# Ordering of the HGRN2 stage's output-weighing step on the Vector engine against the other users of its PSUM output bank

A Trainium2 kernel in raw Bass, reviewed for correctness before it was run.

## The reference

~~~python
import jax, jax.numpy as jnp
from jax import lax
import numpy as np
D_MODEL = 2048
BATCH = 1
SEQ = 512
DEPTH = 1
NORM_EPS = 1e-6
SSD_D_INNER = D_MODEL
SSD_HEAD_DIM = 64
SSD_N_HEADS = SSD_D_INNER // SSD_HEAD_DIM
SSD_D_STATE = 128
SSD_N_GROUPS = 8
SSD_CONV_WIDTH = 4
SSD_CONV_DIM = SSD_D_INNER + 2 * SSD_N_GROUPS * SSD_D_STATE
SSD_CHUNK = 128
HG_D = D_MODEL
HG_N_HEADS = 16
HG_K_DIM = HG_D // HG_N_HEADS
HG_V_DIM = HG_D // HG_N_HEADS
HG_KEY_TOTAL = HG_N_HEADS * HG_K_DIM
HG_VAL_TOTAL = HG_N_HEADS * HG_V_DIM
HG_CHUNK = 64
PEER_HEADS = 8
PEER_N_KEYS = 128
PEER_N_EXPERTS = PEER_N_KEYS * PEER_N_KEYS
PEER_TOPK = 16
PEER_D_QUERY = 256
PEER_D_HALF = PEER_D_QUERY // 2
PEER_TOKEN_BLOCK = 128
IN_SIZES = (SSD_D_INNER, SSD_CONV_DIM, SSD_N_HEADS, HG_KEY_TOTAL, HG_KEY_TOTAL, HG_VAL_TOTAL, HG_D, D_MODEL, D_MODEL)
IN_DIM = SSD_D_INNER + SSD_CONV_DIM + SSD_N_HEADS + 2 * HG_KEY_TOTAL + HG_VAL_TOTAL + HG_D + 2 * D_MODEL
kernel_name = 'hybrid_ssd_hgrn2_peer_block'
def _rms(x32):
    return x32 * lax.rsqrt(jnp.mean(jnp.square(x32), axis=-1, keepdims=True) + NORM_EPS)
def rmsnorm(x, w):
    return (_rms(x.astype(jnp.float32)) * w.astype(jnp.float32)).astype(x.dtype)
def group_rmsnorm(y32, w, groups):
    shp = y32.shape
    yg = _rms(y32.reshape(shp[:-1] + (groups, shp[-1] // groups)))
    return yg.reshape(shp) * w.astype(jnp.float32)
def causal_dwconv(u, w, b):
    k, ch = w.shape
    out = lax.conv_general_dilated(u, w[:, None, :], window_strides=(1,), padding=[(k - 1, 0)],
                                   dimension_numbers=('NWC', 'WIO', 'NWC'), feature_group_count=ch)
    return out + b
def segsum(a):
    t = a.shape[-1]
    aa = jnp.broadcast_to(a[..., :, None], a.shape + (t,))
    aa = jnp.where(jnp.tril(jnp.ones((t, t), dtype=bool), -1), aa, 0.0)
    cs = jnp.cumsum(aa, axis=-2)
    return jnp.where(jnp.tril(jnp.ones((t, t), dtype=bool), 0), cs, -jnp.inf)
def ssd_chunked(xdt, adt, bmat, cmat):
    b, l, h, p = xdt.shape
    g, n = bmat.shape[2], bmat.shape[3]
    r = h // g
    c, s = l // SSD_CHUNK, SSD_CHUNK
    xc = xdt.astype(jnp.float32).reshape(b, c, s, g, r, p)
    bc = bmat.astype(jnp.float32).reshape(b, c, s, g, n)
    cc = cmat.astype(jnp.float32).reshape(b, c, s, g, n)
    ac = adt.astype(jnp.float32).reshape(b, c, s, g, r).transpose(0, 3, 4, 1, 2)
    a_cum = jnp.cumsum(ac, axis=-1)
    lmat = jnp.exp(segsum(ac))
    cb = jnp.einsum('bclgn,bcsgn->bgcls', cc, bc)
    y_diag = jnp.einsum('bgrcls,bcsgrp->bclgrp', cb[:, :, None] * lmat, xc)
    decay_states = jnp.exp(a_cum[..., -1:] - a_cum)
    states = jnp.einsum('bcsgn,bgrcs,bcsgrp->bcgrpn', bc, decay_states, xc)
    states = jnp.concatenate([jnp.zeros_like(states[:, :1]), states], axis=1)
    chunk_decay = jnp.exp(segsum(jnp.pad(a_cum[..., -1], ((0, 0), (0, 0), (0, 0), (1, 0)))))
    states = jnp.einsum('bgrzc,bcgrpn->bzgrpn', chunk_decay, states)[:, :-1]
    y_off = jnp.einsum('bclgn,bcgrpn,bgrcl->bclgrp', cc, states, jnp.exp(a_cum))
    return (y_diag + y_off).reshape(b, l, h, p)
def hgrn2_chunked(q, k, v, log_f):
    b, l, h, dk = q.shape
    dv = v.shape[-1]
    c = l // HG_CHUNK
    def to_chunks(a):
        return a.astype(jnp.float32).reshape(b, c, HG_CHUNK, h, a.shape[-1]).transpose(1, 0, 3, 2, 4)
    causal = jnp.tril(jnp.ones((HG_CHUNK, HG_CHUNK), dtype=bool))[:, :, None]
    def step(state, inp):
        qc, kc, vc, gc = inp
        bcum = jnp.cumsum(gc, axis=2)
        diff = bcum[:, :, :, None, :] - bcum[:, :, None, :, :]
        decay = jnp.exp(jnp.where(causal, diff, -jnp.inf))
        scores = jnp.einsum('bhtk,bhsk,bhtsk->bhts', qc, kc, decay)
        o = (jnp.einsum('bhts,bhsv->bhtv', scores, vc)
             + jnp.einsum('bhtk,bhkv->bhtv', qc * jnp.exp(bcum), state))
        b_end = bcum[:, :, -1:, :]
        state = (jnp.exp(b_end[:, :, 0, :, None]) * state
                 + jnp.einsum('bhsk,bhsv->bhkv', kc * jnp.exp(b_end - bcum), vc))
        return state, o
    s0 = jnp.zeros((b, h, dk, dv), jnp.float32)
    _, o = lax.scan(step, s0, (to_chunks(q), to_chunks(k), to_chunks(v), to_chunks(log_f)))
    return o.transpose(1, 0, 3, 2, 4).reshape(b, l, h, dv)
def mixing_block(h, w_in, conv_w, conv_b, dt_bias, a_log, d_skip, ssd_norm_w, lb, hg_norm_w,
                 w_ssd_br, w_hg_br, w_out):
    bsz, seq, _ = h.shape
    f32 = jnp.float32
    split_at = [int(v) for v in np.cumsum(IN_SIZES)[:-1]]
    z, xbc, dt_raw, hq, hf, hi, hg, gate_s, gate_h = jnp.split(h @ w_in, split_at, axis=-1)
    xbc = jax.nn.silu(causal_dwconv(xbc, conv_w, conv_b))
    xs, bm, cm = jnp.split(xbc, [SSD_D_INNER, SSD_D_INNER + SSD_N_GROUPS * SSD_D_STATE], axis=-1)
    xs = xs.astype(f32).reshape(bsz, seq, SSD_N_HEADS, SSD_HEAD_DIM)
    bm = bm.reshape(bsz, seq, SSD_N_GROUPS, SSD_D_STATE)
    cm = cm.reshape(bsz, seq, SSD_N_GROUPS, SSD_D_STATE)
    dt = jax.nn.softplus(dt_raw.astype(f32) + dt_bias.astype(f32))
    a = -jnp.exp(a_log.astype(f32))
    y = ssd_chunked(xs * dt[..., None], a * dt, bm, cm) + d_skip.astype(f32)[:, None] * xs
    y = y.reshape(bsz, seq, SSD_D_INNER) * jax.nn.silu(z.astype(f32))
    y_ssd = group_rmsnorm(y, ssd_norm_w, SSD_N_GROUPS).astype(h.dtype)
    qh = jax.nn.silu(hq.astype(f32)).reshape(bsz, seq, HG_N_HEADS, HG_K_DIM)
    f = lb + (1.0 - lb) * jax.nn.sigmoid(hf.astype(f32))
    kh = (1.0 - f).reshape(bsz, seq, HG_N_HEADS, HG_K_DIM)
    log_f = jnp.log(f).reshape(bsz, seq, HG_N_HEADS, HG_K_DIM)
    vh = hi.reshape(bsz, seq, HG_N_HEADS, HG_V_DIM)
    o = hgrn2_chunked(qh, kh, vh, log_f)
    o = _rms(o) * hg_norm_w.astype(f32) * jax.nn.silu(hg.astype(f32).reshape(bsz, seq, HG_N_HEADS, HG_V_DIM))
    y_hg = o.reshape(bsz, seq, HG_D).astype(h.dtype)
    mix = jax.nn.sigmoid(gate_s) * (y_ssd @ w_ssd_br) + jax.nn.sigmoid(gate_h) * (y_hg @ w_hg_br)
    return mix @ w_out
def peer_ffn(h, w_q, sub_keys, u, v):
    bsz, seq, d = h.shape
    t = bsz * seq
    hf = h.reshape(t, d)
    q = (hf @ w_q).reshape(t, PEER_HEADS, 2, PEER_D_HALF)
    s = jnp.einsum('thpd,hpkd->thpk', q, sub_keys).astype(jnp.float32)
    s1, i1 = lax.top_k(s[:, :, 0], PEER_TOPK)
    s2, i2 = lax.top_k(s[:, :, 1], PEER_TOPK)
    kk = PEER_TOPK * PEER_TOPK
    cand_s = (s1[..., :, None] + s2[..., None, :]).reshape(t, PEER_HEADS, kk)
    cand_i = (i1[..., :, None] * PEER_N_KEYS + i2[..., None, :]).reshape(t, PEER_HEADS, kk)
    top_s, pos = lax.top_k(cand_s, PEER_TOPK)
    idx = jnp.take_along_axis(cand_i, pos, axis=-1)
    gate = jax.nn.softmax(top_s, axis=-1).astype(h.dtype)
    nb = t // PEER_TOKEN_BLOCK
    hk = PEER_HEADS * PEER_TOPK
    xb = hf.reshape(nb, PEER_TOKEN_BLOCK, d)
    ib = idx.reshape(nb, PEER_TOKEN_BLOCK, hk)
    gb = gate.reshape(nb, PEER_TOKEN_BLOCK, hk)
    def expert_block(args):
        xt, it, gt = args
        act = jax.nn.gelu(jnp.einsum('td,tkd->tk', xt, jnp.take(u, it, axis=0)), approximate=False)
        return jnp.einsum('tk,tkd->td', gt * act, jnp.take(v, it, axis=0))
    out = lax.map(expert_block, (xb, ib, gb))
    return out.reshape(bsz, seq, d)
def setup_inputs(seed: int = 0) -> dict:
    key = jax.random.key(seed)
    ks = jax.random.split(key, 24)
    f32 = jnp.float32
    nrm = lambda k, shp, sc: jax.random.normal(k, shp, f32) * sc
    dt0 = jnp.exp(jax.random.uniform(ks[5], (DEPTH, SSD_N_HEADS), f32, np.log(1e-3), np.log(1e-1)))
    return {
        'x': jax.random.normal(ks[0], (BATCH, SEQ, D_MODEL), f32),
        'norm_mix_w': 1.0 + nrm(ks[1], (DEPTH, D_MODEL), 0.02),
        'w_in': nrm(ks[2], (DEPTH, D_MODEL, IN_DIM), D_MODEL ** -0.5),
        'ssd_conv_w': nrm(ks[3], (DEPTH, SSD_CONV_WIDTH, SSD_CONV_DIM), SSD_CONV_WIDTH ** -0.5),
        'ssd_conv_b': nrm(ks[4], (DEPTH, SSD_CONV_DIM), 0.02),
        'ssd_dt_bias': dt0 + jnp.log(-jnp.expm1(-dt0)),
        'ssd_a_log': jnp.log(jax.random.uniform(ks[6], (DEPTH, SSD_N_HEADS), f32, 1.0, 16.0)),
        'ssd_d': 1.0 + nrm(ks[7], (DEPTH, SSD_N_HEADS), 0.1),
        'ssd_norm_w': 1.0 + nrm(ks[8], (DEPTH, SSD_D_INNER), 0.02),
        'hg_lb': nrm(ks[9], (DEPTH + 1, HG_KEY_TOTAL), 0.1),
        'hg_norm_w': 1.0 + nrm(ks[10], (DEPTH, HG_V_DIM), 0.02),
        'w_ssd_br': nrm(ks[11], (DEPTH, SSD_D_INNER, D_MODEL), SSD_D_INNER ** -0.5),
        'w_hg_br': nrm(ks[12], (DEPTH, HG_D, D_MODEL), HG_D ** -0.5),
        'w_out': nrm(ks[13], (DEPTH, D_MODEL, D_MODEL), D_MODEL ** -0.5),
        'norm_ffn_w': 1.0 + nrm(ks[14], (DEPTH, D_MODEL), 0.02),
        'peer_w_q': nrm(ks[15], (DEPTH, D_MODEL, PEER_HEADS * PEER_D_QUERY), D_MODEL ** -0.5),
        'peer_sub_keys': nrm(ks[16], (DEPTH, PEER_HEADS, 2, PEER_N_KEYS, PEER_D_HALF), PEER_D_HALF ** -0.5),
        'peer_u': nrm(ks[17], (DEPTH, PEER_N_EXPERTS, D_MODEL), D_MODEL ** -0.5),
        'peer_v': nrm(ks[18], (DEPTH, PEER_N_EXPERTS, D_MODEL), PEER_HEADS ** -0.5),
        'final_norm_w': 1.0 + nrm(ks[19], (D_MODEL,), 0.02),
    }
def reference(x, norm_mix_w, w_in, ssd_conv_w, ssd_conv_b, ssd_dt_bias, ssd_a_log, ssd_d, ssd_norm_w,
              hg_lb, hg_norm_w, w_ssd_br, w_hg_br, w_out, norm_ffn_w, peer_w_q, peer_sub_keys,
              peer_u, peer_v, final_norm_w):
    lb_all = jnp.cumsum(jax.nn.softmax(hg_lb.astype(jnp.float32), axis=0), axis=0)
    for layer in range(DEPTH):
        h = rmsnorm(x, norm_mix_w[layer])
        x = x + mixing_block(h, w_in[layer], ssd_conv_w[layer], ssd_conv_b[layer], ssd_dt_bias[layer],
                             ssd_a_log[layer], ssd_d[layer], ssd_norm_w[layer], lb_all[layer],
                             hg_norm_w[layer], w_ssd_br[layer], w_hg_br[layer], w_out[layer])
        h = rmsnorm(x, norm_ffn_w[layer])
        x = x + peer_ffn(h, peer_w_q[layer], peer_sub_keys[layer], peer_u[layer], peer_v[layer])
    return rmsnorm(x, final_norm_w)
_drawn_inputs = setup_inputs
def setup_inputs(seed=0):
    import zlib
    import numpy as np
    out = dict(_drawn_inputs(seed))
    spreads = {}
    factors = {'ssd_norm_w': 31.002,
     'hg_lb': 5.271,
     'hg_norm_w': 44.831,
     'final_norm_w': 24.684,
     'norm_ffn_w': 16.513}
    for name, (base, spread) in spreads.items():
        noise = np.random.default_rng([zlib.crc32(name.encode()), seed]).standard_normal(out[name].shape)
        drawn = base * np.exp(spread * noise) if base else spread * noise
        out[name] = __import__('jax').numpy.asarray(drawn.astype(out[name].dtype))
    for name, factor in factors.items():
        out[name] = (out[name] * factor).astype(out[name].dtype)
    return out
~~~

## The kernel before

This version failed with a data race:

~~~text
PsumBankConflict: PSUM bank conflict (core 0): DVE READ(hg_ps_o) and the earlier Activation READ(hg_ps_o) both use PSUM bank 4, partitions 0-31, and nothing orders them: the earlier instruction is Activation instruction #235 and engine DVE is only synchronized with Activation instructions through #234. Two engines may not access one 2048-byte PSUM bank within the same 32-partition quadrant at the same time, reads included and whether or not their bytes overlap (here partitions 0-127 on Activation and 0-127 on DVE): the bank is one single-ported RAM per partition and the hardware does not arbitrate. On trn2 the NEFF runs to completion and NRT reports TRAINIUM_NC_ERROR_TYPE_PSUM_COLLISION (NRT_EXEC_COMPLETED_WITH_ERR, code 1004), a colliding read can return corrupted data and a colliding Activation or DVE write is mostly dropped; measured for every pairing of a PE write, an Activation read or write and a DVE read or write in one block, clean across quadrants and across banks. Order the two with a semaphore wait, or put them on different banks. (neuron-cc's scheduler fences such pairs, in a pass concourse does not run; Tile serializes the accesses to each PSUM bank.)
Prior Instruction I-2974 : ACT Activation wait:S[hg_b_done]>=4 out=[dt.float32@sb_hg_o_sq_set:[[512, 128], [1, 512]]] in=[dt.float32@hg_ps_o_set:[[512, 128], [1, 512]], 0, 1, 0] func=ActivationFunctionType.Square  update:S[hg_squared]++1
[cut]
~~~

Parts that the change does not touch are left out, as marked.

~~~python
from contextlib import ExitStack, contextmanager
import numpy as np
import concourse.bass as bass
from concourse import mybir
F32 = mybir.dt.float32
F32R = mybir.dt.float32r
U32 = mybir.dt.uint32
ALU = mybir.AluOpType
ACT = mybir.ActivationFunctionType
AX_X = mybir.AxisListType.X
EXP_LN_SET = "natural_log_exp_and_others"
EXP_TANH_SET = "exp_and_others"
P = 128
T = 512
D = 2048
KT = D // P
CH = 128
NC = T // CH
EPS = 1e-6
SSD_GROUPS = 8
SSD_HEADS = 32
HPG = SSD_HEADS // SSD_GROUPS
HD = 64
SSD_TILES = 6
CONV = 4
HG_HEADS = 16
HG_TILES = 4
LEVELS = 7
HALVES = [CH >> (l + 1) for l in range(LEVELS)]
PEER_HEADS = 8
KEYS = 128
TOPK = 16
GT = 32
HK = PEER_HEADS * TOPK
PIECE = 4
OWN = CH
REST = T - OWN
NEG = -3.0e38
# ... lines 39 to 56 left out
def semaphores(nc, stage):
    with ExitStack() as ctx:
        made = []
        def sem(name):
            made.append(ctx.enter_context(nc.semaphore(f"{stage}_{name}")))
# ... lines 62 to 68 left out
class Ring:
    def __init__(self, nc, ctx):
        sb = lambda n, dt: ctx.enter_context(nc.sbuf_tensor(f"ring_{n}", [P, 2, D], dt))
        sem = lambda n: ctx.enter_context(nc.semaphore(f"ring_{n}"))
# ... lines 73 to 111 left out
def norm_stage(nc, name, src, weight, work, ones, eps, load=None, split=None, store=None, ring=None,
               first_tiles=None, keep=None, mean=None):
    with ExitStack() as ctx:
# ... lines 115 to 117 left out
        if mean is None:
            mean = ctx.enter_context(nc.psum_tensor(f"{name}_mean", [P, T], F32))
        rstd = ctx.enter_context(nc.sbuf_tensor(f"{name}_rstd", [P, T], F32))
        landed = [sem(f"landed{q}") for q in range(4)]
        squared, summed, rooted, scaled, high_done, stored, act_done = (
            sem(n) for n in ("squared", "summed", "rooted", "scaled", "high_done", "stored", "act_done"))
        normed_dve, normed_pool = sem("normed_dve"), sem("normed_pool")
        QUARTER = KT // 4
# ... lines 126 to 159 left out
        def _(act):
            nc.scalar.preload_act_table_set(EXP_LN_SET)
            if not summed_before:
                for q in range(4):
                    if load is not None:
                        act.wait_ge(landed[q], 16)
                    sl = slice(q * QUARTER, (q + 1) * QUARTER)
                    nc.scalar.activation(work[:, sl], src[:, sl], ACT.Square).then_inc(squared, 1)
                act.wait_ge(summed, 1)
            nc.scalar.activation(rstd[:], mean[:], ACT.Ln, bias=eps, scale=1.0 / D).then_inc(act_done, 1)
# ... lines 170 to 179 left out
        def _(pe):
            if ring is not None:
                nc.tensor.nop().then_inc(ring.used, 2)
            if not summed_before:
                for k in range(KT):
                    pe.wait_ge(squared, k // QUARTER + 1)
                    last = nc.tensor.matmul(mean[:], ones, work[:, k], start=(k == 0), stop=(k == KT - 1))
                last.then_inc(summed, 1)
        @block.vector
        def _(dve):
            for k in range(KT):
                if not summed_before:
                    dve.wait_ge(squared, k // QUARTER + 1)
                ins = nc.vector.tensor_scalar(scaled_in[:, k], src[:, k], weight[:, k:k + 1], None, ALU.mult)
            ins.then_inc(scaled, 1)
# ... lines 195 to 200 left out
def ssd_stage(nc, dram, ring, h, const, y_out, following):
    G = SSD_GROUPS
    with ExitStack() as ctx:
        sb = lambda n, s, dt=F32: ctx.enter_context(nc.sbuf_tensor(f"sb_ssd_{n}", s, dt))
        ps = lambda n, s: ctx.enter_context(nc.psum_tensor(f"ssd_{n}", s, F32))
# ... lines 206 to 261 left out
        mixed_ready = sem("mixed_ready")
        b_done = sem("b_done")
        state_ready = sem("state_ready")
        y_read = sem("y_read")
        gated = sem("gated")
        squared = sem("squared")
        summed = sem("summed")
        rooted = sem("rooted")
# ... lines 270 to 302 left out
        def _(act):
# ... lines 304 to 313 left out
            def body(u, proj, comp, fin):
                p, f = u - 1, u - 2
                for s in range(SSD_TILES):
                    if proj:
                        split_high(nc, act, ring, (s + 1) % 2, SSD_TILES * u + s + 1, 3 * u + (s + 1) // 2)
                    if s == 0 and fin:
                        act.wait_ge(gated, f + 1)
                        nc.scalar.activation(y_sq[:], y[:], ACT.Square).then_inc(squared, 1)
                    if proj:
                        if s < 4:
# ... lines 324 to 348 left out
        def _(pe):
# ... lines 350 to 376 left out
            def part_b(p, c):
# ... lines 378 to 390 left out
                if c < NC - 1:
                    last = nc.tensor.matmul(ps_state[:], b_tok[:, c], x_dec[:].rearrange("p h d -> p (h d)"),
                                            start=True, stop=True)
                last.then_inc(b_done, 1)
            def body(u, proj, comp, fin):
                p, f = u - 1, u - 2
                for s in range(SSD_TILES):
# ... lines 398 to 413 left out
                    if s == 1:
                        if fin:
                            pe.wait_ge(squared, f + 1)
                            pe.wait_ge(decayed, NC * f + NC + 1)
                            for t in range(2):
# ... lines 419 to 441 left out
        def _(dve):
# ... lines 443 to 502 left out
            def next_state(p, c):
                dve.wait_ge(b_done, NC * p + c + 1)
                new = ps_state[:].rearrange("p (h d) -> p h d", h=HPG)
                if c == 0:
# ... lines 507 to 524 left out
            def body(u, proj, comp, fin):
                p, f = u - 1, u - 2
                for s in range(SSD_TILES):
                    if s == 0:
                        if fin:
                            dve.wait_ge(b_done, NC * f + NC)
                            for t in range(2):
                                ins = v.scalar_tensor_tensor(y[:, t], act_in[:, t], d_col[:, ds(2 * f + t, 1)],
# ... lines 533 to 594 left out
def hg_stage(nc, dram, ring, h, const, y_out, following):
    H = HG_HEADS
    L7, L8, LK, LQ = LEVELS, LEVELS + 1, LEVELS + 2, LEVELS + 3
    with ExitStack() as ctx:
        sb = lambda n, s, dt=F32: ctx.enter_context(nc.sbuf_tensor(f"sb_hg_{n}", s, dt))
        ps = lambda n, s: ctx.enter_context(nc.psum_tensor(f"hg_{n}", s, F32))
# ... lines 601 to 644 left out
        probs_ready = sem("probs_ready")
        b_done = sem("b_done")
        state_ready = sem("state_ready")
        squared, summed, rooted = sem("squared"), sem("summed"), sem("rooted")
        o_weighed = sem("o_weighed")
        o_ready = sem("o_ready")
# ... lines 651 to 653 left out
        FIRST_EXP = 5
# ... lines 655 to 680 left out
        def _(act):
# ... lines 682 to 685 left out
            def body(u, proj, comp, fin):
# ... lines 687 to 717 left out
                if comp:
                    act.wait_ge(b_done, NC * p + NC)
                    nc.scalar.activation(o_sq[:], ps_o[:], ACT.Square).then_inc(squared, 1)
                if proj:
                    next_high(3)
# ... lines 723 to 733 left out
        @block.tensor
        def _(pe):
            def turn(dst, src):
                for c in range(NC):
                    last = nc.tensor.transpose(dst[:, c * P:(c + 1) * P], src[:, c * CH:(c + 1) * CH],
                                               const["ident"])
                last.then_inc(turned, 1)
            def part_a(p, c):
                pe.wait_ge(a_read, NC * p + c + 1)
                tok = slice(c * CH, (c + 1) * CH)
                for l in range(LEVELS):
                    nc.tensor.matmul(ps_lev[:, l], lev[:, l, tok], lev[:, l, tok], start=True, stop=True)
                nc.tensor.matmul(ps_lev[:, LEVELS], lev[:, LK, tok], lev[:, LQ, tok],
                                 start=True, stop=True).then_inc(a_done, 1)
            def part_b(p, c):
                tok = slice(c * CH, (c + 1) * CH)
                pe.wait_ge(probs_ready, NC * p + c + 1)
                if c == 0:
                    pe.wait_ge(o_weighed, p + 1)
                    pe.wait_ge(turned_read, 2 * p + 2)
                last = nc.tensor.matmul(ps_o[:, tok], v_tok[:, c], probs[:, c % 2], start=True, stop=(c == 0))
                if c > 0:
                    pe.wait_ge(state_ready, (NC - 1) * p + c)
                    last = nc.tensor.matmul(ps_o[:, tok], state[:], qe[:, tok], start=False, stop=True)
                if c < NC - 1:
                    last = nc.tensor.matmul(ps_state[:], k_tok[:, c], v_tok[:, c], start=True, stop=True)
                last.then_inc(b_done, 1)
            def body(u, proj, comp, fin):
                p, e = u - 1, u - 2
                def half(s, i):
                    n = HG_TILES * u + s
                    if not proj:
                        return
                    if i == 0:
                        pe.wait_ge(ring.low_ready, ring.base + n + 1)
                        pe.wait_ge(acc_read, n + 1)
                    last = product(nc, acc[s % 2][:], ring.high[:, s % 2], ring.low[:, s % 2], h[0], h[1],
                                   range(i * KT // 2, (i + 1) * KT // 2))
                    if i == 1:
                        last.then_inc(ring.used, 1)
                half(0, 0)
                if fin:
                    pe.wait_ge(squared, e + 1)
                    nc.tensor.matmul(ps_k[:], const["ones"], o_sq[:], start=True, stop=True).then_inc(summed, 1)
                if comp:
                    pe.wait_ge(lev_ready, p + 2)
                    turn(ps_v, v)
                    part_a(p, 0)
                half(0, 1)
                if comp:
                    pe.wait_ge(o_ready, p + 1)
                    turn(ps_k, lev[:, L8])
                    part_a(p, 1)
                half(1, 0)
                if comp:
                    part_b(p, 0)
                    part_a(p, 2)
                half(1, 1)
                if comp:
                    part_b(p, 1)
                    part_a(p, 3)
                half(2, 0)
                if comp:
                    part_b(p, 2)
                half(2, 1)
                if comp:
                    part_b(p, 3)
                half(3, 0)
                half(3, 1)
            body(0, True, False, False)
            body(1, True, True, False)
            with pe.Fori(2, H) as u:
                body(u, True, True, True)
            body(H, False, True, True)
            body(H + 1, False, False, True)
        @block.vector
        def _(dve):
            chain = Chain(dve, vec_done)
            vec = nc.vector
            vec.nop().then_inc(acc_read, 2)
            vec.nop().then_inc(a_read, 1)
            vec.nop().then_inc(o_weighed, 1)
            vec.nop().then_inc(o_ready, 1)
            vec.nop().then_inc(lev_ready, 1)
            vec.memset(eps4[:], 4.0 * EPS)
            dve.wait_ge(consts, 32)
            dve.wait_ge(o_stored, 16)
            chain.after(vec.tensor_scalar(norm_w[:], norm_w[:], 0.5, None, ALU.mult))
            chain.after(vec.tensor_tensor(lb_max[:], lb_in[:, 0], lb_in[:, 1], ALU.max))
            vec.tensor_tensor(lb_in[:], lb_in[:], lb_max[:].unsqueeze(1).to_broadcast([P, 2, KT]),
                              ALU.subtract).then_inc(lb_step, 1)
            dve.wait_ge(lb_step, 2)
            chain.after(vec.tensor_tensor(lb_max[:], lb_in[:, 0], lb_in[:, 1], ALU.add))
            chain.after(vec.reciprocal(lb_max[:], lb_max[:]))
            chain.after(vec.tensor_tensor(lb[:, 0], lb_in[:, 0], lb_max[:], ALU.mult))
            chain.after(vec.tensor_scalar(lb[:, 1], lb[:, 0], -1.0, 1.0, ALU.mult, ALU.add))
            def take_f(u):
                dve.wait_ge(f_exp, u + 1)
                vec.tensor_scalar(sg[:], f[:], 1.0, None, ALU.add).then_inc(acc_read, 1)
                dve.wait_ge(acc_read, HG_TILES * u + 3)
                chain.after(vec.reciprocal(sg[:], sg[:]))
                vec.tensor_scalar(f[:], sg[:], lb[:, 1, ds(u, 1)], lb[:, 0, ds(u, 1)],
                                  ALU.mult, ALU.add).then_inc(f_ready, 1)
                dve.wait_ge(f_ready, u + 1)
                chain.after(vec.tensor_scalar(k[:], f[:], -1.0, 1.0, ALU.mult, ALU.add))
            def sum_logs(u):
                dve.wait_ge(f_log, u + 1)
                for c in range(NC):
                    tok = slice(c * CH, (c + 1) * CH)
                    ins = vec.tensor_tensor_scan(b[:, tok], const["ones"][:, 0:CH], b[:, tok], 0.0,
                                                 ALU.mult, ALU.add)
                ins.then_inc(b_ready, 1)
            def twice_swish(dst, src, tanh_done, value, taken):
                dve.wait_ge(tanh_done, value)
                vec.scalar_tensor_tensor(dst[:], sg[:], 1.0, src[:], ALU.add, ALU.mult).then_inc(acc_read, 1)
                dve.wait_ge(acc_read, taken)
            def take_probs(p, c):
                dve.wait_ge(a_done, NC * p + c + 1)
                if c > 0:
                    dve.wait_ge(probs_ready, NC * p + c)
                vec.tensor_tensor(masked[:], ps_lev[:], mask[:], ALU.mult).then_inc(a_read, 1)
                dve.wait_ge(a_read, NC * p + c + 2)
                vec.tensor_reduce(probs[:, c % 2], masked[:].rearrange("p l t -> p t l"), AX_X,
                                  ALU.add).then_inc(probs_ready, 1)
            def next_state(p, c):
                dve.wait_ge(b_done, NC * p + c + 1)
                if c == 0:
                    vec.tensor_copy(state[:], ps_state[:]).then_inc(state_ready, 1)
                else:
                    vec.scalar_tensor_tensor(state[:], state[:], k_end[:, c:c + 1], ps_state[:],
                                             ALU.mult, ALU.add).then_inc(state_ready, 1)
            halves = lambda x, w: x.rearrange("p (n a w) -> p n a w", a=2, w=w)
            def exponents(u):
                dve.wait_ge(b_ready, u + 1)
                for l, w in enumerate(HALVES):
                    src, dst = halves(b[:], w), halves(lev[:, l], w)
                    ref = src[:, :, 0, w - 1:w].to_broadcast([P, T // (2 * w), w])
                    vec.tensor_tensor(dst[:, :, 1, :], src[:, :, 1, :], ref, ALU.subtract)
                    ins = vec.tensor_tensor(dst[:, :, 0, :], ref, src[:, :, 0, :], ALU.subtract)
                    if l == FIRST_EXP - 1:
                        ins.then_inc(lev_diff, 1)
                vec.tensor_copy(lev[:, L7], b[:])
                chunks = lambda x: x.rearrange("p (c t) -> p c t", c=NC)
                vec.tensor_tensor(chunks(lev[:, L8]), chunks(b[:])[:, :, CH - 1:CH].to_broadcast([P, NC, CH]),
                                  chunks(b[:]), ALU.subtract).then_inc(lev_diff, 1)
            def weigh(u, p, comp):
                for l, w in enumerate(HALVES):
                    if l == 0:
                        dve.wait_ge(lev_exp, 2 * u + 1)
                    if l == FIRST_EXP:
                        dve.wait_ge(lev_exp, 2 * u + 2)
                    dst = halves(lev[:, l], w)
                    vec.tensor_tensor(dst[:, :, 1, :], dst[:, :, 1, :], halves(q[:], w)[:, :, 1, :], ALU.mult)
                    vec.tensor_tensor(dst[:, :, 0, :], dst[:, :, 0, :], halves(k[:], w)[:, :, 0, :], ALU.mult)
                vec.tensor_copy(lev[:, LK], k[:])
                vec.tensor_copy(lev[:, LQ], q[:])
                if comp:
                    dve.wait_ge(b_done, NC * p + NC)
                vec.tensor_tensor(qe[:], lev[:, L7], q[:], ALU.mult)
                dve.wait_ge(k_end_ready, u + 1)
                vec.tensor_tensor(lev[:, L8], lev[:, L8], k[:], ALU.mult).then_inc(lev_ready, 1)
                dve.wait_ge(lev_ready, u + 2)
            def body(u, proj, comp, fin):
                p, e = u - 1, u - 2
                n = HG_TILES * u
                if comp:
                    dve.wait_ge(turned, 2 * p + 1)
                    vec.tensor_copy(v_tok[:].rearrange("p c v -> p (c v)"), ps_v[:]).then_inc(turned_read, 1)
                if fin:
                    dve.wait_ge(rooted, e + 1)
                    dve.wait_ge(o_weighed, e + 2)
                    vec.tensor_tensor(o_norm[:], o_norm[:], ps_k[:], ALU.mult).then_inc(o_ready, 1)
                if comp:
                    take_probs(p, 0)
                if proj:
                    take_f(u)
                if comp:
                    dve.wait_ge(turned, 2 * p + 2)
                    vec.tensor_copy(k_tok[:].rearrange("p c v -> p (c v)"), ps_k[:]).then_inc(turned_read, 1)
                    take_probs(p, 1)
                if proj:
                    sum_logs(u)
                if comp:
                    next_state(p, 0)
                    take_probs(p, 2)
                    next_state(p, 1)
                if proj:
                    twice_swish(q, acc[1], q_tanh, u + 1, n + 4)
                    if comp:
                        dve.wait_ge(a_done, NC * p + NC)
                    exponents(u)
                if comp:
                    take_probs(p, 3)
                    next_state(p, 2)
                if proj:
                    weigh(u, p, comp)
                    dve.wait_ge(ring.used, ring.base + n + 5)
                    vec.tensor_copy(v[:], acc[0][:]).then_inc(acc_read, 1)
                    dve.wait_ge(acc_read, n + 5)
                if comp:
                    dve.wait_ge(b_done, NC * p + NC)
                    dve.wait_ge(o_stored, 16 * p + 16)
                    if fin:
                        dve.wait_ge(o_ready, e + 2)
                    vec.scalar_tensor_tensor(o_norm[:], ps_o[:], norm_w[:, 0:1], og[:],
                                             ALU.mult, ALU.mult).then_inc(o_weighed, 1)
                    dve.wait_ge(o_weighed, p + 2)
                if proj:
                    twice_swish(og, acc[1], g_tanh, u + 1, n + 6)
            body(0, True, False, False)
            body(1, True, True, False)
            with dve.Fori(2, H) as u:
                chain.enter(u - 2, 2)
                body(u, True, True, True)
            chain.leave(H - 2)
            body(H, False, True, True)
            body(H + 1, False, False, True)
    ring.base += H * HG_TILES
def mix_stage(nc, name, w, ring, h, y_src, prior, dst, following):
    with ExitStack() as ctx:
        sb = lambda n, s, dt=F32: ctx.enter_context(nc.sbuf_tensor(f"sb_{name}_{n}", s, dt))
        ps = lambda n, s: ctx.enter_context(nc.psum_tensor(f"{name}_{n}", s, F32))
        sem = ctx.enter_context(semaphores(nc, name))
        y_raw = sb("y_raw", [P, 2, PIECE, T])
        y_high = sb("y_high", [P, KT, T], F32R)
        y_low = sb("y_low", [P, KT, T], F32R)
        half_tanh = sb("half_tanh", [P, T])
        gate = sb("gate", [P, T])
        mixed = sb("mixed", [P, T])
        before = sb("before", [P, T])
        acc = [ps(f"acc{i}", [P, T]) for i in range(2)]
        y_landed = [sem("y_landed0"), sem("y_landed1")]
        y_high_ready, y_low_ready = sem("y_high_ready"), sem("y_low_ready")
        gate_tanh, gate_ready = sem("gate_tanh"), sem("gate_ready")
        mixed_ready, stored, before_landed, vec_done = (
            sem("mixed_ready"), sem("stored"), sem("before_landed"), sem("vec_done"))
        block = ctx.enter_context(nc.Block())
        @block.sync
        def _(sp):
            for i in range(KT // PIECE):
                if i >= 2:
                    sp.wait_ge(y_low_ready, i - 1)
                sp.dma_start(y_raw[:, i % 2], y_src[i * PIECE:(i + 1) * PIECE].rearrange("k p t -> p k t")
                             ).then_inc(y_landed[i % 2], 16)
            def rest(n, load):
                if load:
                    for s in range(2):
                        load_tile(sp, ring, s, one(w[ds(2 * n + 2 + s, 1)]), 2 * n + 2 + s)
                if prior is not None:
                    sp.dma_start(before[:], one(prior[ds(n, 1)])).then_inc(before_landed, 16)
                sp.wait_ge(mixed_ready, n + 1)
                sp.dma_start(one(dst[ds(n, 1)]), mixed[:]).then_inc(stored, 16)
            with sp.Fori(0, KT - 1) as n:
                rest(n, True)
            load_ahead(sp, ring, 2 * KT, following)
            rest(KT - 1, False)
            sp.wait_ge(stored, 16 * KT)
        @block.gpsimd
        def _(pool):
            split_low_all(nc, pool, ring, 2 * KT)
        @block.scalar
        def _(act):
            split_high(nc, act, ring, 1, 1, 0)
            for i in range(KT // PIECE):
                act.wait_ge(y_landed[i % 2], 16 * (i // 2) + 16)
                nc.scalar.activation(y_high[:, i * PIECE:(i + 1) * PIECE], y_raw[:, i % 2],
                                     ACT.Copy).then_inc(y_high_ready, 1)
            def body(n):
                act.wait_ge(ring.used, ring.base + 2 * n + 3)
                act.wait_ge(gate_ready, n + 1)
                nc.scalar.activation(half_tanh[:], acc[0][:], ACT.Tanh, scale=0.5).then_inc(gate_tanh, 1)
                split_high(nc, act, ring, 0, 2 * n + 2, n + 1)
            with act.Fori(0, KT - 1) as n:
                body(n)
                split_high(nc, act, ring, 1, 2 * n + 3, n + 1)
            body(KT - 1)
        @block.tensor
        def _(pe):
            def body(n, first):
                pe.wait_ge(ring.low_ready, ring.base + 2 * n + 1)
                if not first:
                    pe.wait_ge(gate_tanh, n)
                product(nc, acc[0][:], ring.high[:, 0], ring.low[:, 0], h[0], h[1]).then_inc(ring.used, 1)
                pe.wait_ge(ring.low_ready, ring.base + 2 * n + 2)
                if not first:
                    pe.wait_ge(mixed_ready, n)
                product(nc, acc[1][:], ring.high[:, 1], ring.low[:, 1], y_high, y_low,
                        wait_piece=(lambda i: pe.wait_ge(y_low_ready, i)) if first else None).then_inc(ring.used, 1)
            body(0, True)
            with pe.Fori(1, KT) as n:
                body(n, False)
        @block.vector
        def _(dve):
            chain = Chain(dve, vec_done)
            nc.vector.nop().then_inc(gate_ready, 1)
            for i in range(KT // PIECE):
                dve.wait_ge(y_high_ready, i + 1)
                piece = slice(i * PIECE, (i + 1) * PIECE)
                nc.vector.tensor_tensor(y_low[:, piece], y_raw[:, i % 2], y_high[:, piece].bitcast(F32),
                                        ALU.subtract).then_inc(y_low_ready, 1)
            def body(n, first):
                dve.wait_ge(gate_tanh, n + 1)
                if not first:
                    dve.wait_ge(mixed_ready, n)
                nc.vector.tensor_scalar(gate[:], half_tanh[:], 1.0, 0.5, ALU.add, ALU.mult).then_inc(gate_ready, 1)
                dve.wait_ge(gate_ready, n + 2)
                dve.wait_ge(ring.used, ring.base + 2 * n + 4)
                if not first:
                    dve.wait_ge(stored, 16 * n)
                product_done = nc.vector.tensor_tensor(mixed[:], acc[1][:], gate[:], ALU.mult)
                if prior is None:
                    product_done.then_inc(mixed_ready, 1)
                else:
                    chain.after(product_done)
                    dve.wait_ge(before_landed, 16 * n + 16)
                    nc.vector.tensor_tensor(mixed[:], mixed[:], before[:], ALU.add).then_inc(mixed_ready, 1)
            body(0, True)
            with dve.Fori(1, KT) as n:
                chain.enter(n - 1, 0 if prior is None else 1)
                body(n, False)
    ring.base += 2 * KT
def out_stage(nc, dram, ring, m, mix, x_mid, mean, ones, following):
    with ExitStack() as ctx:
        sb = lambda n, s, dt=F32: ctx.enter_context(nc.sbuf_tensor(f"sb_out_{n}", s, dt))
        sem = ctx.enter_context(semaphores(nc, "out"))
        raw = sb("raw_mix", [P, 2, PIECE, T])
        m_high, m_low = m
        acc = [ctx.enter_context(nc.psum_tensor(f"out_acc{i}", [P, T], F32)) for i in range(2)]
        landed = [sem("mix_landed0"), sem("mix_landed1")]
        x_landed, m_high_ready, m_low_ready, added = (sem("x_landed"), sem("m_high_ready"),
                                                      sem("m_low_ready"), sem("added"))
        square = sb("square", [P, 2, T])
        squared = sem("squared")
        summed = sem("summed")
        w = dram["w_out"]
        block = ctx.enter_context(nc.Block())
        @block.sync
        def _(sp):
            for i in range(KT // PIECE):
                if i >= 2:
                    sp.wait_ge(m_low_ready, i - 1)
                sp.dma_start(raw[:, i % 2], mix[i * PIECE:(i + 1) * PIECE].rearrange("k p t -> p k t")
                             ).then_inc(landed[i % 2], 16)
            sp.dma_start(x_mid[:], dram["x_t"]).then_inc(x_landed, 16)
            with sp.Fori(1, KT // 2) as i:
                for s in range(2):
                    load_tile(sp, ring, s, one(w[ds(2 * i + s, 1)]), 2 * i + s)
            load_ahead(sp, ring, KT, following)
        @block.gpsimd
        def _(pool):
            split_low_all(nc, pool, ring, KT)
        @block.scalar
        def _(act):
            split_high(nc, act, ring, 1, 1, 0)
            for i in range(KT // PIECE):
                act.wait_ge(landed[i % 2], 16 * (i // 2) + 16)
                nc.scalar.activation(m_high[:, i * PIECE:(i + 1) * PIECE], raw[:, i % 2],
                                     ACT.Copy).then_inc(m_high_ready, 1)
            def square_of(n, slot):
                act.wait_ge(added, n + 3)
                act.wait_ge(summed, n + 1)
                nc.scalar.activation(square[:, slot], x_mid[:, ds(n, 1)].rearrange("p a t -> p (a t)"),
                                     ACT.Square).then_inc(squared, 1)
            split_high(nc, act, ring, 0, 2, 1)
            square_of(0, 0)
            with act.Fori(1, KT // 2) as i:
                for s in range(2):
                    split_high(nc, act, ring, 1 - s, 2 * i + (s + 1), i + s)
                    square_of(2 * i + (s - 1), 1 - s)
            square_of(KT - 1, 1)
        @block.tensor
        def _(pe):
            nc.tensor.nop().then_inc(summed, 2)
            def project(n, slot):
                pe.wait_ge(ring.low_ready, ring.base + n + 1)
                pe.wait_ge(added, n + 1)
                product(nc, acc[slot][:], ring.high[:, slot], ring.low[:, slot], m_high, m_low,
                        wait_piece=lambda j: pe.wait_ge(m_low_ready, j)).then_inc(ring.used, 1)
            def sum_squares(n, slot, start=False, stop=False):
                pe.wait_ge(squared, n + 1)
                nc.tensor.matmul(mean[:], ones, square[:, slot], start=start, stop=stop,
                                 skip_group_check=True).then_inc(summed, 1)
            project(0, 0)
            project(1, 1)
            sum_squares(0, 0, start=True)
            with pe.Fori(1, KT // 2) as i:
                for s in range(2):
                    project(2 * i + s, s)
                    sum_squares(2 * i + (s - 1), 1 - s)
            sum_squares(KT - 1, 1, stop=True)
        @block.vector
        def _(dve):
            nc.vector.nop().then_inc(added, 2)
            for i in range(KT // PIECE):
                dve.wait_ge(m_high_ready, i + 1)
                piece = slice(i * PIECE, (i + 1) * PIECE)
                nc.vector.tensor_tensor(m_low[:, piece], raw[:, i % 2], m_high[:, piece].bitcast(F32),
                                        ALU.subtract).then_inc(m_low_ready, 1)
            dve.wait_ge(x_landed, 16)
            with dve.Fori(0, KT // 2) as i:
                for s in range(2):
# ... lines 1135 to 1141 left out
def route_stage(nc, dram, ring, h, const, scratch, row_of, weight, following):
    with ExitStack() as ctx:
        sb = lambda n, s, dt=F32: ctx.enter_context(nc.sbuf_tensor(f"sb_rt_{n}", s, dt))
        ps = lambda n, s: ctx.enter_context(nc.psum_tensor(f"rt_{n}", s, F32))
        sem = ctx.enter_context(semaphores(nc, "rt"))
        HEADS = PEER_HEADS
        FIRST = 4 * HEADS
        BEFORE = 2 * HEADS
        PAIRS = (KEYS - BEFORE) // 2
        GROUP = 4
        BANKS = 4
        BLOCK_TURNS = GT // GROUP // BANKS
        GATE_PAIRS = REST // GROUP // BANKS
        BLOCKS = REST // GT
        FREE_PAIRS = 2
        SLOTS = 4
        GATE_TILES = 2 * GATE_PAIRS
        LATE = KEYS - BEFORE - 2 * FREE_PAIRS - GATE_TILES
# ... lines 1160 to 1483 left out
def output_stage(nc, dram, ring, x_mid, const, scratch, row_of, weight):
    with ExitStack() as ctx:
        sb = lambda n, s, dt=F32: ctx.enter_context(nc.sbuf_tensor(f"sb_op_{n}", s, dt))
        sem = ctx.enter_context(semaphores(nc, "op"))
        GROUP = 4
        N = KEYS // GROUP
        OUTS = 8
# ... lines 1491 to 1498 left out
        ps_out = [ctx.enter_context(nc.psum_tensor(f"op_out{i}", [P, T], F32)) for i in range(OUTS)]
# ... lines 1500 to 1641 left out
def peer_front(nc, dram, ring, h, const, vecs, mix, scratch, row_of, weight):
    with ExitStack() as tmp:
        x_mid = tmp.enter_context(nc.sbuf_tensor("x_mid_front", [P, KT, T], F32))
        mean = tmp.enter_context(nc.psum_tensor("mean_of_squares", [P, T], F32))
        out_stage(nc, dram, ring, h, mix, x_mid, mean, const["ones"], dram["w_query"])
        work = tmp.enter_context(nc.sbuf_tensor("ffn_work", [P, KT, T], F32))
# ... lines 1648 to 1651 left out
def peer_back(nc, dram, ring, const, vecs, scratch, row_of, weight, out):
    with ExitStack() as ctx:
        x_mid = ctx.enter_context(nc.sbuf_tensor("x_mid_back", [P, KT, T], F32))
        output_stage(nc, dram, ring, x_mid, const, scratch, row_of, weight)
        work = ctx.enter_context(nc.sbuf_tensor("final_work", [P, KT, T], F32))
        norm_stage(nc, "final", x_mid, vecs["final_norm_w"], work, const["ones"], const["eps"], store=out)
SHAPES = {
# ... lines 1659 to 1670 left out
def program(nc):
    dram = {n: nc.dram_tensor(n, s, F32, kind="ExternalInput").ap() for n, s in SHAPES.items()}
    out = nc.dram_tensor("out_t", [P, KT, T], F32, kind="ExternalOutput").ap()
    y_ssd = nc.dram_tensor("y_ssd", [KT, P, T], F32).ap()
    y_hg = nc.dram_tensor("y_hg", [KT, P, T], F32).ap()
    mix_s = nc.dram_tensor("mix_s", [KT, P, T], F32).ap()
    mix = nc.dram_tensor("mix", [KT, P, T], F32).ap()
    scratch = {n: nc.dram_tensor(n, s, F32).ap() for n, s in (
        ("gates", [REST // GT, P, KEYS, GT]), ("gelu", [KEYS, P, REST]), ("x_mid", [P, KT, T]))}
    with ExitStack() as ctx:
        sb = lambda n, s, dt=F32: ctx.enter_context(nc.sbuf_tensor(n, s, dt))
# ... lines 1682 to 1684 left out
        with ExitStack() as rings:
            ring = Ring(nc, rings)
            with ExitStack() as products:
                h = [products.enter_context(nc.sbuf_tensor(f"h_{n}", [P, KT, T], F32R)) for n in ("high", "low")]
                with ExitStack() as tmp:
                    x = tmp.enter_context(nc.sbuf_tensor("x", [P, KT, T], F32))
                    work = tmp.enter_context(nc.sbuf_tensor("x_work", [P, KT, T], F32))
# ... lines 1692 to 1699 left out
def load_constants(nc, ctx, dram):
    sb = lambda n, s: ctx.enter_context(nc.sbuf_tensor(n, s, F32))
# ... lines 1702 to 1704 left out
    landed = ctx.enter_context(nc.semaphore("c_landed"))
# ... lines 1706 to 1771 left out
~~~

## The change

In `hg_stage` both ScalarE and VectorE read the head output `ps_o` straight from PSUM: ScalarE squares it for the RMS norm, and VectorE multiplies it by the norm weight and the gate. The change makes VectorE start its read only after ScalarE's Square of the same head has signalled `squared`. The two reads of one PSUM bank then happen one after the other. ScalarE has itself waited for the last matmul of that head, so the `squared` wait also stands in for the `b_done` wait it replaces.

~~~diff
--- before.py
+++ after.py
@@ -930,9 +930,9 @@
                     dve.wait_ge(ring.used, ring.base + n + 5)
                     vec.tensor_copy(v[:], acc[0][:]).then_inc(acc_read, 1)
                     dve.wait_ge(acc_read, n + 5)
                 if comp:
-                    dve.wait_ge(b_done, NC * p + NC)
+                    dve.wait_ge(squared, p + 1)
                     dve.wait_ge(o_stored, 16 * p + 16)
                     if fin:
                         dve.wait_ge(o_ready, e + 2)
                     vec.scalar_tensor_tensor(o_norm[:], ps_o[:], norm_w[:, 0:1], og[:],
~~~

## The check

The check is the build for the chip, then a run in the instruction-level simulator with its race detector on. The run must end, and the outputs must be finite and agree with the reference within bounds. The ways it can end:

A. it passes
B. a data race: two accesses to the same memory (SBUF, PSUM or DRAM) that nothing orders, a PSUM bank conflict among them
C. a semaphore race: a wait that different increments can meet, or an increment or clear that is not ordered with a wait and can change what the wait sees
D. deadlock or hang: instructions wait on each other for ever, whether the build finds the cycle, the simulator stops, or the run times out
E. NaN or inf turns up in an output or on the way
F. wrong values: finite, but they differ from the reference by more than the check allows
G. a read of memory that was never written or still holds another tile's data, or an access out of bounds
H. the build refuses the kernel: no space, an operand or instruction that the hardware rules do not allow, or a check of the builder such as low-precision accumulation
I. the chip stops the program with an error

## The review, before the run

**The reported conflict.** `ps_o` is [128, 512] fp32, one whole bank. The Trainium skill's PSUM page says two engines may not touch one bank and quadrant at once, reads included. Before, ScalarE's Square and VectorE's `scalar_tensor_tensor(o_norm[:], ps_o[:], ...)` both started from `b_done >= NC*p + NC`. Now VectorE waits on `squared >= p + 1`, and that increment is attached to the Square itself, so it marks completion.

**Count of `squared`.** The visible increment is `.then_inc(squared, 1)`, once per `comp` trip on ScalarE. The `comp` trips are u = 1 to 16, so p = 0 to 15. After head p the value is p + 1, and VectorE waits for 1 to 16. PE's `pe.wait_ge(squared, e + 1)` is a second waiter on a count that only rises, which is harmless.

**The dropped `b_done` wait.** ScalarE executes `act.wait_ge(b_done, NC * p + NC)` just before the Square, so PE's last write reaches VectorE through ScalarE. With `proj` true, `weigh` also waits on the same `b_done` value directly. Only `body(H, False, True, True)` depends on the transitive path alone, since `next_state(p, 2)` there proves just 4p + 3. An ordering checker must follow such chains, and the chain is complete.

**Reuse of `ps_o` by PE.** `part_b(p, 0)` waits `o_weighed >= p + 1`. With the initial nop, that means head p-1 has been weighed. The weighing now follows the Square, so PE's overwrite comes after both reads. ScalarE's next Square follows PE's writes through `b_done`, hence also the earlier VectorE read.

**Deadlock.** VectorE now stalls until ScalarE reaches the Square of trip u.
- That Square needs `part_b(p, 3)`, which needs `probs_ready` 4p + 4 and `state_ready` 3p + 3. `take_probs(p, 3)` and `next_state(p, 2)` both precede the new wait.
- PE's `half(2, *)` before it needs `acc_read` 4u + 3, supplied by `take_f`.
- `half(3, 0)` needs 4u + 4, supplied by q, and comes after `part_b(p, 3)`.
- The operations behind the new wait are `o_weighed` p + 2 and the `og` step (`acc_read` 4u + 6). In the visible code these feed `part_b(p + 1, 0)` and `half(1, 0)` of the next trip, both later than the awaited Square.
- `next_high(3)` follows the Square and prepares the next trip's first tile, so it is not needed before the Square. The Square never waits on VectorE's weighing.

**`o_sq`.** PE reads it in trip u+1 before its `part_b` calls. The next Square waits on `b_done` from after that read.

**`o_norm` and `og`.** The `o_stored` and `o_ready` waits still guard rewriting `o_norm`. `dve.wait_ge(o_weighed, p + 2)` still precedes the overwrite of `og`. At the weighing, `og` belongs to head p, because head u's `og` is computed afterwards.

**Other banks.**
- `ps_k` passes from PE to ScalarE to VectorE by `summed`, `rooted` and `o_ready`, and PE takes it back after `turned_read`.
- `ps_state` is guarded by `state_ready`.
- `ps_lev` is guarded by `a_read`.
- For q and g, VectorE's read of `acc[1]` follows `q_tanh` or `g_tanh`.

**Values and build.** No operand, shape, dtype or allocation changes. The factor of two in q is matched by `eps4`, and the one in `og` by `norm_w * 0.5`. The weighing has one PSUM tensor input. `p + 1` is the same kind of loop-register expression as the other waits use.

**Least trusted place.** The cut ScalarE lines before and after the Square deserve the least trust. A wait there on `o_weighed` p + 2 or `acc_read` n + 6 before the Square would close a cycle, though nothing visible suggests one. The former failure came at `b_done >= 4`, the first head, so later trips with `fin` and any stages that follow had not been exercised by that run.

Chances: A 0.78, B 0.09, C 0.01, D 0.05, E 0.01, F 0.03, G 0.01, H 0.01, I 0.01.

Forecast: A

## The result

The version failed with a data race.

~~~text
RaceCondition: Single-core race (core 0)
READ(sb_hg_v) without proper synchronization with prior op WRITE(sb_hg_v) which is DVE instruction #1522, but this READ is only synchronized with DVE instructions through #1521.
Prior Instruction I-4268 : DVE TensorCopy wait:S[ring_used]>=R[DVE_tmp_4265] out=[dt.float32@sb_hg_v_set:[[512, 128], [1, 512]]] in=[dt.float32@hg_acc0_set:[[512, 128], [1, 512]]]  update:S[hg_acc_read]++1
Current Instruction I-3869 :  PE Matmult wait:S[hg_lev_ready]>=17 out=[dt.float32@hg_ps_v_set:[[512, 128], [1, 128]]] in=[dt.float32@c_ident_set:[[128, 128], [1, 128]], dt.float32@sb_hg_v_set:[[512, 128], [1, 128]]] start_tensor_calc=True stop_tensor_calc=True is_transpose=True tile_size=(128, 128) tile_position=(0, 0) 
~~~

## The repair

A later version passed the same check. Against the failing version:

~~~diff
--- before.py
+++ after.py
@@ -771,18 +771,19 @@
                                    range(i * KT // 2, (i + 1) * KT // 2))
                     if i == 1:
                         last.then_inc(ring.used, 1)
                 half(0, 0)
                 if fin:
                     pe.wait_ge(squared, e + 1)
                     nc.tensor.matmul(ps_k[:], const["ones"], o_sq[:], start=True, stop=True).then_inc(summed, 1)
                 if comp:
                     pe.wait_ge(lev_ready, p + 2)
+                    pe.wait_ge(acc_read, HG_TILES * p + 5)
                     turn(ps_v, v)
                     part_a(p, 0)
                 half(0, 1)
                 if comp:
                     pe.wait_ge(o_ready, p + 1)
                     turn(ps_k, lev[:, L8])
                     part_a(p, 1)
                 half(1, 0)
                 if comp:
~~~

## Why

The racing access is not the one the change touched. It is the SBUF tile `v`, written by VectorE and read by PE through `turn(ps_v, v)`. The same lines stand in the version before. That version's run stopped earlier, at the PSUM conflict on `ps_o`, so it never reached this read.

**What PE waits for.** Before the transpose of `v`, PE has `pe.wait_ge(lev_ready, p + 2)`. On VectorE the matching increment hangs on the last multiply of `weigh`, `vec.tensor_tensor(lev[:, L8], lev[:, L8], k[:], ALU.mult).then_inc(lev_ready, 1)`. The write of `v` comes after that: `vec.tensor_copy(v[:], acc[0][:]).then_inc(acc_read, 1)`. So `lev_ready` at p + 2 says nothing about head p's write of `v`. This matches the message: PE is ordered through #1521, and the copy is #1522, the next VectorE instruction.

**Why only the last head shows it.** The `acc_read` count starts at 2 from the nop. Trip u adds four:
- `take_f` brings it to 4u + 3.
- The q swish brings it to 4u + 4.
- The copy of `v` brings it to 4u + 5.
- The g swish brings it to 4u + 6.

PE transposes head p's `v` in trip u = p + 1, where the copy's value is 4p + 5 = 4u + 1. With `proj` true, `half(0, 0)` runs first and executes `pe.wait_ge(acc_read, n + 1)` with n = 4u. That wait exists to let PE reuse an accumulator, but its value is exactly the copy's. It orders the transpose by accident of position.

In `body(H, False, True, True)`, `half` leaves at once through `if not proj: return`. The wait disappears and the transpose stays. The message names this trip. `lev_ready` reaches 17 = 1 + 16, and p + 2 = 17 gives p = 15, u = 16. The missing order is `acc_read` at 65. The last `acc_read` wait PE has executed is `half(3, 0)` of trip 15, for 64, which is the q swish and one short.

**The repair.** `pe.wait_ge(acc_read, HG_TILES * p + 5)` before `turn(ps_v, v)` waits for the copy itself, 65 at p = 15. It supplies a real ordering and does not merely hide the report.
- For p up to 14 it repeats what `half(0, 0)` already waited for.
- The total is 2 + 64 = 66, so 65 can be met.
- The copy of trip 15 waits on `ring.base + n + 5`, which PE's `half(2, 1)` of that trip supplies earlier in PE's code, so no cycle arises.

The repaired version passed the check.

**What has no part in it.** The change under review, `dve.wait_ge(squared, p + 1)`, neither causes nor affects this race; the repair leaves it in place. It held as far as the failing run went. PE had passed `part_b(14, 0)`, which needs `o_weighed >= 15`, so heads 0 to 13 had been weighed without a bank conflict. The passing run covers the rest.

**Not settled.** The message proves that nothing orders the pair. It does not show whether the transpose read old bytes of `v` in simulated time. The same wait alone on the version before is not run; its `ps_o` conflict would still stand there.

## On a chip

It can do harm: if PE has finished `half(3, 1)` of trip 15 and the `o_sq` matmul of trip 16, which waits on `squared`, by the time `lev_ready` reaches 17, it can transpose `v` while VectorE is still copying, and the last head then gets some of the previous head's values with no error raised. The Trainium skill's big-picture page says that the engines run in parallel and are ordered only through semaphores. Whether the timing on silicon would expose it is not run.

## The review in hindsight

The review traced the changed `squared` wait correctly, and the runs bear that part out. The step that went wrong is the sweep of the rest: under "**Other banks.**" it lists `ps_k`, `ps_state`, `ps_lev` and `acc[1]`, and moves on to "No operand, shape, dtype or allocation changes." `ps_v` and its source `v` are not in the list. The review nowhere checks `v`, an SBUF tile that VectorE writes and PE reads.

Two of its own sentences pointed at the place. It wrote that "Only `body(H, False, True, True)` depends on the transitive path alone", noting for VectorE that the `proj`-false trip loses a wait. It did not ask the same of PE. It also wrote that "later trips with `fin` and any stages that follow had not been exercised by that run", yet put 0.09 on B and named the cut ScalarE lines as least trusted.

The visible code was enough to point at the fault. For `turn(ps_v, v)`, the producer `vec.tensor_copy(v[:], acc[0][:])` stands after `weigh`, where `lev_ready` is raised. The only visible wait that covers it, `acc_read >= n + 1`, sits behind `if not proj: return`. Only an order reached through cut lines could have stood in for it, and the message shows that none does.

## What to carry to other kernels

When a run stops at its first race, the code after that point is unchecked, so a fix of that race calls for a check of every cross-engine buffer, not only the one reported. For each read, find the instruction that carries the awaited increment and check whether the write is issued after it, in which case the wait does not cover it. A write issued before it is not thereby proved complete: DMAs, for one, need not complete in issue order. Then go through the first and last trips of a software pipeline with their flags set: a wait inside a skipped helper may have been the only thing ordering an access that is not skipped.
